# A change to a kernel

A Trainium2 kernel in raw Bass. Each change is traced through the code before it is run; then its result is given, and at the end why.

## The inputs

From the reference program:

~~~python
D_MODEL = 1024
BATCH = 1
SEQ = 512
DEPTH = 2
POOL_WIDTH = D_MODEL // 4
FOURIER_WIDTH = D_MODEL // 4
ATTN_WIDTH = D_MODEL // 2
POOL_WINDOWS = (2, 4, 8, 16)
N_POOL_GROUPS = len(POOL_WINDOWS)
POOL_GROUP_DIM = POOL_WIDTH // N_POOL_GROUPS
N_FOURIER_GROUPS = 4
FOURIER_GROUP_DIM = FOURIER_WIDTH // N_FOURIER_GROUPS
ATTN_HEADS = 4
ATTN_HEAD_DIM = ATTN_WIDTH // (2 * ATTN_HEADS)
ATTN_V_DIM = 2 * ATTN_HEAD_DIM
Q_BLOCK = 128
D_FF = 2816
IN_COLS = POOL_WIDTH + FOURIER_WIDTH + 3 * ATTN_WIDTH
NORM_EPS = 1e-6
HEAD_DIM = 64
N_HEADS_MOBA = 6
N_HEADS_DIL = 6
N_HEADS_MEM = 4
D_MOBA = N_HEADS_MOBA * HEAD_DIM
D_DIL = N_HEADS_DIL * HEAD_DIM
D_MEM = N_HEADS_MEM * HEAD_DIM
D_MIX = D_MOBA + D_DIL + D_MEM
D_IN = 4 * D_MOBA + 4 * D_DIL + 2 * D_MEM
N_MEM = 256
MOBA_BLOCK = 256
MOBA_TOPK = 3
MOBA_Q_CHUNK = 32
DIL_PATTERNS = ((128, 1), (512, 4), (2048, 16))
ROPE_THETA = 10000.0
EPS = 1e-6
_drawn_inputs = setup_inputs
def setup_inputs(seed=0):
    out = dict(first_inputs(seed))
    for name, value in second_inputs(seed + 1).items():
        if name != "x":
            out[name + "_2"] = value
    return out
def setup_inputs(seed=0):
    import zlib
    import numpy as np
    out = dict(_drawn_inputs(seed))
    spreads = {}
    factors = {'mem_2': 2.718, 'norm_g_2': 8.0, 'mem_norm_g_2': 8.0, 'qk_g_2': 8.0}
    for name, (base, spread) in spreads.items():
        noise = np.random.default_rng([zlib.crc32(name.encode()), seed]).standard_normal(out[name].shape)
        drawn = base * np.exp(spread * noise) if base else spread * noise
        out[name] = __import__('jax').numpy.asarray(drawn.astype(out[name].dtype))
    for name, factor in factors.items():
        out[name] = (out[name] * factor).astype(out[name].dtype)
    return out
~~~

## The kernel

This version passes the check below. Parts that the changes do not touch are left out, as marked.

~~~python
from contextlib import ExitStack
import math
import numpy as np
import concourse.bass as bass
from concourse import mybir
F32 = mybir.dt.float32
F32R = mybir.dt.float32r
ALU = mybir.AluOpType
ACT = mybir.ActivationFunctionType
AX_X = mybir.AxisListType.X
P = 128
D = 1024
T = 512
KB = D // P
TB = T // P
LAYERS = 2
FF = 2816
FB = FF // P
PANEL = 2048
LO_PARTS = 4
EPS = 1e-6
MASKED = -1e30
UP_PANELS = FB
DOWN_PANELS = FB // 2
FFN_PANELS = UP_PANELS + DOWN_PANELS
MIX_PANELS = 12
OUT_PANELS = 4
LAYER1_PANELS = 2 * FFN_PANELS + MIX_PANELS + OUT_PANELS
GROUPS = 8
LAYER2_PANELS = 2 * GROUPS + OUT_PANELS
BASE2 = LAYERS * LAYER1_PANELS
ALL_PANELS = BASE2 + LAYERS * LAYER2_PANELS
SPARE_PANELS = 2
DOWN_ORDER = [4, 5, 6, 7, 0, 1, 2, 3]
DONE_ORDER = [0, 1, 4, 6, 7, 5, 2, 3]
WARM = 6
X_PAIRS = [0, 4, 6, 2]
SUM_BANK = 4
MEAN_BLOCK = 3
HEADS1 = 4
UNITS1 = HEADS1 * TB
SLOPES = [2.0 ** (-8.0 * (i + 1) / HEADS1) for i in range(HEADS1)]
PAD = 8
WINDOWS = (2, 4, 8, 16)
TOE = 2 * T - P
G_FFN1, G_MIX, G_FFN2, G_POOL, G_HEAD, G_KEEP, G_LAM, NV1 = 0, 8, 16, 24, 26, 30, 31, 32
G_NORM, G_MEM, G_QK, NV2 = 0, 8, 16, 32
C_ID, C_MEAN, C_HALF, C_HEAD = range(4)
NC = 4 * P + 1
MIX_ORDER = (
# ... lines 51 to 61 left out
MIX_UNITS = [(kind, c, i % 4 if i < BEFORE1 else 2 + c, ends) for i, (kind, c, ends) in enumerate(MIX_ORDER)]
MEAN_STEPS = {UNITS1 - 4: 0, UNITS1 - 2: 1, UNITS1 + 1: 2, UNITS1 + 5: 3}
MEAN_BANKS = (2, 3, 2, 3)
FILL_STEPS = {5: 20, 7: 21, 8: 22, 9: 23, 10: 24, 11: 25}
NORM_STEPS = {UNITS1 + 1: 0, UNITS1 + 2: 1, UNITS1 + 4: 2, UNITS1 + 7: 3}
WHOLE = ("q", "k", "v")
NORMED = ("a", "f")
NU = len(MIX_UNITS)
NORMED_BEFORE = [sum(u[0] in NORMED for u in MIX_UNITS[:i]) for i in range(NU + 1)]
SPLIT_BEFORE = [sum(u[0] not in WHOLE for u in MIX_UNITS[:i]) for i in range(NU + 1)]
READY_BEFORE = [sum(u[3] is None for u in MIX_UNITS[:i]) for i in range(NU + 1)]
READY1 = READY_BEFORE[NU]
STEPS = 8
MEM_UNITS = 2 * TB
GROUP_PAIRS = GROUPS - 2
UNITS2 = MEM_UNITS + GROUP_PAIRS * TB
class Stage:
    def __init__(self, l, gi, branch):
        self.l, self.gi, self.branch = l, gi, branch
        self.memory = branch is None
        self.last = gi == GROUPS - 1
        if self.memory:
            self.every, self.widths = 1, [256] * MEM_UNITS
            self.u0, self.outs0 = UNITS2 * l, GROUPS * l
        else:
            self.every, self.widths = 2, [P * (b + 1) for b in range(TB)]
            self.u0 = UNITS2 * l + MEM_UNITS + TB * (gi - 2)
            self.outs0 = GROUPS * l + gi
LAG_ATT = 1
LAG_TR = 2
LAG_OUT = 3
LAG_Y = 4
Y_ORDER = [6, 7, 0, 1, 2, 3, 4, 5]
def lagged(here, before, s, lag):
    i = s - lag
    stage = here if i >= 0 else before
    i %= STEPS
    if stage is None or s - lag >= STEPS or i % stage.every:
        return None
    return stage, i // stage.every
def ends_group(u):
    return u % TB == TB - 1
def run_stages(l, step, producer, last=None, tail=None):
    before = None
    for gi in range(1, GROUPS):
        here = Stage(l, gi, None if gi == 1 else (gi - 2) // 3)
        produce = producer(l, gi) if gi + 1 < GROUPS else last
        for s in range(STEPS):
            step(here, before, s, produce)
        before = here
    for s in range(LAG_Y):
        step(None, before, s, tail)
# ... lines 114 to 151 left out
def build(nc, x, mem, stream, vecs, consts, dist, masks, recip, rope, out):
    ctx = ExitStack()
    with ctx:
        def sb(name, shape, dt=F32, stack=ctx):
            return stack.enter_context(nc.sbuf_tensor(name, shape, dt))
        def sem(name):
            return ctx.enter_context(nc.semaphore(name))
# ... lines 159 to 166 left out
        first.close()
        mix = ExitStack()
        q_sb = sb("q_sb", [P, HEADS1, T], F32, mix)
        k_sb = sb("k_sb", [P, HEADS1, T], F32, mix)
# ... lines 171 to 179 left out
        prob1 = sb("prob1", [P, 2, 2, T], F32, mix)
        pool = ExitStack()
        rec_sb = sb("rec_sb", [P, 2, T], F32, pool)
        apad = sb("apad", [P, 2, T + 2 * PAD], F32, pool)
        win = sb("win", [P, 2, T + 2 * PAD], F32, pool)
        pool.close()
        att1 = sb("att1", [P, 2, T], F32, mix)
        at_sb = sb("at_sb", [P, TB, T], F32, mix)
        mix.close()
        two = ExitStack()
        memn = sb("memn", [P, KB, 256], F32, two)
        vp = sb("vp", [P, TB, 2, P], F32, two)
# ... lines 192 to 196 left out
        att2 = sb("att2", [P, 2, T], F32, two)
        over = ExitStack()
        mh_hi = sb("mh_hi", [P, KB, 256], F32R, over)
        over.close()
        pt = sb("pt", [P, 2, TB, T], F32, two)
        mh_lo = sb("mh_lo", [P, KB, 256], F32R, two)
# ... lines 203 to 205 left out
        prob2 = sb("prob2", [P, 2, T], F32, two)
        two.close()
        sb("region", [P, 2 * FB * T])
        w_hi = sb("w_hi", [P, 2, PANEL], F32R)
        w_lo = sb("w_lo", [P, 2, PANEL], F32R)
        h_hi = sb("h_hi", [P, KB, T], F32R)
        h_lo = sb("h_lo", [P, KB, T], F32R)
        x_sb = sb("x_sb", [P, KB, T])
        raw = sb("raw", [P, 2, PANEL])
        cst = sb("cst", [P, NC])
        vec_sb = sb("vec_sb", [P, LAYERS * (NV1 + NV2) + KB + 8])
        v1_all = vec_sb[:, 0:LAYERS * NV1]
        v2_all = vec_sb[:, LAYERS * NV1:LAYERS * (NV1 + NV2)]
        fin_g = vec_sb[:, LAYERS * (NV1 + NV2):LAYERS * (NV1 + NV2) + KB]
        lam_sb = vec_sb[0:64, LAYERS * (NV1 + NV2) + KB:LAYERS * (NV1 + NV2) + KB + 8]
        fin_sq = sb("fin_sq", [P, KB])
        fin_g2 = sb("fin_g2", [P, KB])
        nlam_all = sb("nlam_all", [P, LAYERS])
        mem_rstd = sb("mem_rstd", [P, 256])
        scale2 = sb("scale2", [P, T])
        eps2 = sb("eps2", [P, T])
        sq = sb("sq", [P, 2, T])
        ms = sb("ms", [P, 2, T])
        guess = sb("guess", [P, 2, T])
        newt = sb("newt", [P, 2, T])
        hraw = sb("hraw", [P, 2, T])
        mx = sb("mx", [P, 2, 2])
        nmx = sb("nmx", [P, 2, 2])
        ssum = sb("ssum", [P, 2, 2])
        rsum = sb("rsum", [P, 2, 2])
        tok_rstd = sb("tok_rstd", [P, TB])
        tick = sb("tick", [P, 2])
        eps = cst[:, NC - 1:NC]
        def const(i):
            return cst[:, i * P:(i + 1) * P]
        ps = ctx.enter_context(nc.psum_tensor("ps", [P, 8, 512], F32))
        in_x = [sem(f"in_x{i}") for i in range(len(X_PAIRS))]
        in_cst = sem("in_cst")
        in_small = sem("in_small")
        in_mix = sem("in_mix")
        in_two = sem("in_two")
        raw_ready = [sem("raw_ready0"), sem("raw_ready1")]
        hi_split = sem("hi_split")
        lo_split = sem("lo_split")
        panel_done = sem("panel_done")
        x_ready = sem("x_ready")
        square_ready = sem("square_ready")
        square_sum = sem("square_sum")
        mean_ready = sem("mean_ready")
        guess_ready = sem("guess_ready")
        h_ready = sem("h_ready")
        h_hi_ready = sem("h_hi_ready")
# ... lines 258 to 287 left out
        s_oms = sem("s_oms")
        s_oraw = sem("s_oraw")
        s_oguess = sem("s_oguess")
        s_y = sem("s_y")
        h_free = sem("h_free")
        mem_sq = sem("mem_sq")
        mem_sum = sem("mem_sum")
        mem_guess = sem("mem_guess")
        mem_normed = sem("mem_normed")
        memh_ready = sem("memh_ready")
        chunk_ready = sem("chunk_ready")
        hn_in = sem("hn_in")
        hn_mm = sem("hn_mm")
        hn_ms = sem("hn_ms")
        hn_rot = sem("hn_rot")
        xs_ready = sem("xs_ready")
        turned = sem("turned")
        hn_guess = sem("hn_guess")
        hn_out = sem("hn_out")
        v_in = sem("v_in")
        v_tr = sem("v_tr")
        v_thi = sem("v_thi")
        g_in = sem("g_in")
        t_scores, t_max, t_exp, t_att, t_tr, t_thi = (
            sem(f"t_{n}") for n in ("scores", "max", "exp", "att", "tr", "thi"))
        t_rsum = sem("t_rsum")
        t_o = sem("t_o")
        t_y = sem("t_y")
        y_ready = sem("y_ready")
        stored = sem("stored")
        block = ctx.enter_context(nc.Block())
        units1 = [(h, b) for h in range(HEADS1) for b in range(TB)]
        @block.sync
        def _(sp):
            sp.dma_start(raw[:, 0, :], stream[0]).then_inc(raw_ready[0], 16)
            for i, m in enumerate(X_PAIRS):
                sp.dma_start(x_sb[:, m:m + 2, :], x.rearrange("p (k n) -> p k n", k=KB)[:, m:m + 2, :]).then_inc(in_x[i], 16)
# ... lines 325 to 331 left out
            def turn(l, gi, j):
                rot = 12 * l + 2 * (gi - 2) + j
                sp.wait_ge(xs_ready, rot + 1)
                if rot:
                    sp.wait_ge(hn_rot, rot)
                for i in range(4):
                    o, n = 32 * i, 32 * (i ^ 1)
                    sp.dma_start(hraw[o:o + 32, 1, :], xs[n:n + 32, j, :]).then_inc(turned, 16)
# ... lines 340 to 351 left out
        def _(gp):
            with gp.Fori(0, (ALL_PANELS + SPARE_PANELS) // 2) as i:
                for s in range(2):
                    for part in range(LO_PARTS):
                        if part % 2 == 0:
                            gp.wait_ge(hi_split, 4 * i + 2 * s + part // 2 + 1)
                        c = slice(PANEL // LO_PARTS * part, PANEL // LO_PARTS * (part + 1))
                        gp.tensor_tensor(w_lo[:, s, c], raw[:, s, c], w_hi[:, s, c].bitcast(F32),
                                         ALU.subtract).then_inc(lo_split, 1)
        @block.tensor
        def _(pe):
            def three(dst, l_hi, l_lo, r_hi, r_lo, first, last):
                pe.matmul(dst, l_hi, r_hi, start=first, stop=False)
                pe.matmul(dst, l_hi, r_lo, start=False, stop=False)
                return pe.matmul(dst, l_lo, r_hi, start=False, stop=last)
            def panel(p):
                pe.wait_ge(lo_split, LO_PARTS * (p + 1))
            def part(p, q):
                pe.wait_ge(lo_split, LO_PARTS * p + q + 1)
            def first_panel(n, p, s):
                part(p, 0)
                pe.wait_ge(x_ready, 8 * n + 2)
                w = [t[:, s, :].rearrange("p (k g n) -> p k g n", k=KB, g=2) for t in (w_hi, w_lo)]
                for i, k in enumerate(DONE_ORDER):
                    if i in (2, 3):
                        part(p, i)
                    pe.wait_ge(h_ready, 8 * n + i + 1)
                    for g in range(2):
                        mm = three(ps[:, g, :], w[0][:, k, g, :], w[1][:, k, g, :],
                                   h_hi[:, k, :], h_lo[:, k, :], i == 0, i == KB - 1)
                mm.then_inc(panel_done, 1)
            def square_mean(n):
                pe.wait_ge(square_sum, n + 1)
                pe.matmul(ps[:, SUM_BANK, :], const(C_MEAN), sq[:, 0, :], start=True, stop=True).then_inc(mean_ready, 1)
            def up(p, c, s, n=None):
                panel(p)
                w = [t[:, s, :].rearrange("p (k g n) -> p k g n", k=KB, g=2) for t in (w_hi, w_lo)]
                for k in range(KB):
                    if n is not None and k == MEAN_BLOCK:
                        if n == 0:
                            pe.wait_ge(in_cst, 16)
                        square_mean(n)
                    for g in range(2):
                        mm = three(ps[:, 2 * (c % 2) + g, :], w[0][:, k, g, :], w[1][:, k, g, :],
                                   h_hi[:, k, :], h_lo[:, k, :], k == 0, k == KB - 1)
                mm.then_inc(panel_done, 1)
            def down(p, d, s, F, first=False, last=False):
                panel(p)
                w = [t[:, s, :].rearrange("p (f n) -> p f n", f=2) for t in (w_hi, w_lo)]
# ... lines 401 to 410 left out
            def feed_forward(n, F, p0, odd):
                first_panel(n, p0, odd)
                up(p0 + 1, 1, 1 - odd, n)
                def two_up(i):
                    for c in range(2):
                        pe.wait_ge(gate_up_out, FB * F + 2 * i + c - 1)
                        up(p0 + 2 * i + c, c, (odd + c) % 2)
                if n == 0:
                    two_up(1)
                    pe.wait_ge(mem_sq, 2)
                    pe.matmul(ps[:, 5, 0:256], const(C_MEAN), mem_sqs[:, 0, 0:256],
                              start=True, stop=True).then_inc(mem_sum, 1)
                with pe.Fori(2 if n == 0 else 1, FB // 2) as i:
                    two_up(i)
# ... lines 425 to 427 left out
                for d in range(1, DOWN_PANELS):
                    pe.wait_ge(hid_ready, FB * F + (FB if d == DOWN_PANELS - 1 else FB - 2))
                    down(pd + d, d, (odd + d) % 2, F, last=(d == DOWN_PANELS - 1))
            def project_out(p0, odd, ready, order=range(KB), begun=(0, 0, 0, 0), frees=False):
                for j in range(OUT_PANELS):
                    for g in range(2):
# ... lines 434 to 446 left out
            def project(j, g, s, k, i):
                w = [t[:, s, :].rearrange("p (k g n) -> p k g n", k=KB, g=2) for t in (w_hi, w_lo)]
                return three(ps[:, DONE_ORDER[2 * j + g], :], w[0][:, i, g, :], w[1][:, i, g, :],
                             h_hi[:, k, :], h_lo[:, k, :], i == 0, i == KB - 1)
            def mixer1(l, n, p0):
                lo0 = NU * l
                def finish(i, mm):
                    mm.then_inc(unit_ready if MIX_UNITS[i][3] is None else panel_done, 1)
                def free_bank(i):
                    pe.wait_ge(unit_lo, lo0 + i - 3)
                def feature_major(i, j):
                    w = [t[:, (j + 1) % 2, :].rearrange("p (k g n) -> p k g n", k=KB, g=2) for t in (w_hi, w_lo)]
                    for g in range(2):
                        if i + g >= 4:
                            free_bank(i + g)
                        for k in range(KB):
                            if g == 0 and k % 2 == 0:
                                part(p0 + j, k // 2)
                            mm = three(ps[:, MIX_UNITS[i + g][2], :], w[0][:, k, g, :], w[1][:, k, g, :],
                                       h_hi[:, k, :], h_lo[:, k, :], k == 0, k == KB - 1)
                        finish(i + g, mm)
                    return i + 2
# ... lines 469 to 505 left out
                def yf(p, e, c, ts):
                    w = [t[:, e, :].rearrange("p (t n) -> p t n", t=TB) for t in (w_hi, w_lo)]
                    s = slice(256 * c + P * e, 256 * c + P * e + P)
                    for t in ts:
                        if c == 0:
                            part(p, t)
                        mm = three(ps[:, 2 + c, :], fc_hi[:, t, s], fc_lo[:, t, s],
                                   w[0][:, t, :], w[1][:, t, :], e == 0 and t == 0, e == 1 and t == TB - 1)
                    return mm
# ... lines 515 to 557 left out
                for s in range(UNITS1 + 6):
# ... lines 559 to 587 left out
                    if s in MEAN_STEPS:
# ... lines 589 to 594 left out
                        pe.matmul(ps[:, MEAN_BANKS[h], :], const(C_HEAD), sq[:, h % 2, :],
                                  start=True, stop=True).then_inc(s_osum, 1)
                    fill(s)
                project_out(p0 + MIX_PANELS, 1, lambda k: pe.wait_ge(s_y, HEADS1 * l + k - 3),
                            begun=(KB - 1, KB - 1, 0, 0), frees=True)
            def chunk_slices(s):
                return [t[:, s, :].rearrange("p (k g n) -> p k g n", k=KB, g=2) for t in (w_hi, w_lo)]
            def mem_chunk(c, p, act_hi, act_lo, width):
                w = chunk_slices(c // 2)
                for k in range(KB):
                    if c % 2 == 0 and k % 2 == 0:
                        part(p + c // 2, k // 2)
                    mm = three(ps[:, c, 0:width], w[0][:, k, c % 2, :], w[1][:, k, c % 2, :],
                               act_hi[:, k, :], act_lo[:, k, :], k == 0, k == KB - 1)
                mm.then_inc(panel_done if c % 2 else chunk_ready, 1)
            def head_mean(G, j, width):
                pe.wait_ge(hn_in, 2 * G + j + 1)
                pe.matmul(ps[:, 5 + 2 * j, 0:width], const(C_HALF), sq[:, j, 0:width],
                          start=True, stop=True).then_inc(hn_mm, 1)
            def scores(stage, u):
                b, w = u % TB, slice(0, stage.widths[u])
                c = slice(P * b, P * b + P)
                for h in range(2):
                    r = slice(64 * h, 64 * h + 64)
                    if stage.memory:
                        q, k = mq[r, u // TB, c], km[r, u // TB, w]
                    else:
                        q, k = qk[r, 0, c], qk[r, 1, w]
                    mm = pe.matmul(ps[:, h, w], q, k, start=True, stop=True)
                return mm
            def outputs(stage, u):
                kbs = 2 if stage.memory else TB
                for kb in range(kbs):
                    for h in range(2):
                        r = slice(64 * h, 64 * h + 64)
                        if stage.memory:
                            c, v = slice(0, T), vm[:, kb, u // TB, h, r]
                        else:
                            c, v = slice(P * kb, T), vp[:, kb, h, r]
                        mm = pe.matmul(ps[r, 5, c], v, pt[:, h, kb, c], start=kb == 0, stop=kb == kbs - 1)
                return mm
            def attention_step(here, before, s, produce):
# ... lines 637 to 656 left out
                if unit:
# ... lines 658 to 663 left out
                    for h in range(2):
                        for kb in range(stage.widths[u] // P):
# ... lines 666 to 668 left out
                            else:
                                dst, src = ps[:, 2 + h, P * kb:P * kb + P], att2[:, h, P * kb:P * kb + P]
                            mm = pe.transpose(dst, src, const(C_ID))
                    mm.then_inc(t_tr, 1)
                if produce:
                    produce(s)
                if here and not here.memory and s == 3:
                    pe.wait_ge(v_in, 7 * here.l + here.gi)
                    pe.wait_ge(t_y, GROUPS * here.l + here.gi)
                    for tb in range(TB):
                        mm = pe.transpose(ps[:, 5, P * tb:P * tb + P],
                                          hraw[:, 0, P * tb:P * tb + P], const(C_ID))
                    mm.then_inc(v_tr, 1)
            def pieces(p, c, bank, ks):
                w = chunk_slices(p % 2)
                for k in ks:
                    if c == 0 and k % 2 == 0:
                        part(p, k // 2)
                    mm = three(ps[:, bank, :], w[0][:, k, c, :], w[1][:, k, c, :],
                               h_hi[:, k, :], h_lo[:, k, :], k == 0, k == KB - 1)
                if KB - 1 in ks:
                    mm.then_inc(panel_done if c else chunk_ready, 1)
            def producer(l, gi):
                base = BASE2 + LAYER2_PANELS * l
                G = GROUPS * l + gi + 1
                p_gv = base + 2 * (gi + 1) + 1
                p_qk = base + 2 * (gi + 2)
                more = gi + 2 < GROUPS
                halves = [range(KB // 2), range(KB // 2, KB)]
                quarters = [range(KB // 4 * i, KB // 4 * (i + 1)) for i in range(4)]
                def mean(j):
                    pe.matmul(ps[:, 7, :], const(C_HALF), sq[:, j, :], start=True, stop=True).then_inc(hn_mm, 1)
                def step(s):
                    if gi == 1 and s == 0:
                        pieces(p_gv - 1, 1, 4, range(KB))
                    if s == 0 and not more:
                        pe.wait_ge(xs_ready, 12 * l + 2 * (gi - 1) + 1)
                    if s == 2:
                        pe.wait_ge(hn_in, 2 * G + 2)
                    if not more:
                        pieces(p_gv, s // 4, (6, 4)[s // 4], quarters[s % 4])
                    elif s < 4:
                        pieces(p_gv, s // 2, (7, 4)[s // 2], halves[s % 2])
                    else:
                        if s == 6:
                            pe.wait_ge(v_in, 7 * l + gi + 1)
                        pieces(p_qk, s // 2 - 2, (6, 4)[s // 2 - 2], halves[s % 2])
                    if s == 2:
                        if more:
                            pe.wait_ge(gate_raw, 7 * l + gi + 1)
                        mean(0)
                    if s == 3:
                        pe.wait_ge(hn_ms, 2 * G + 1)
                        mean(1)
                return step
            def stack2(l):
# ... lines 725 to 735 left out
                pe.wait_ge(square_sum, n + 1)
                mm = pe.matmul(ps[:, 6, :], const(C_MEAN), y[:, 0, :], start=True, stop=True)
                if l == 0:
                    mm = pe.matmul(ps[:, 4, :], const(C_MEAN), prob2[:, 1, :], start=True, stop=True)
                mm.then_inc(mean_ready, 1)
                mem_chunk(1, p0 + 2, h_hi, h_lo, T)
# ... lines 742 to 747 left out
                for c in range(2):
                    for tb in range(2):
                        mm = pe.transpose(ps[:, 4, 256 * tb + P * c:256 * tb + P * c + P],
                                          hraw[:, c, P * tb:P * tb + P], const(C_ID))
                mm.then_inc(v_tr, 1)
                mem_chunk(3, p0 + 2, h_hi, h_lo, T)
# ... lines 754 to 756 left out
                def tail(s):
                    if s > 3:
                        return
                    g = s // 2
                    if s == 0:
                        pe.wait_ge(t_max, UNITS2 * (l + 1))
                    for i in range(4) if s % 2 == 0 else range(4, KB - 1):
                        part(p0 + 2 * GROUPS, i // 2)
                        pe.wait_ge(y_ready, 8 * l + i + 1)
                        project(0, g, 0, Y_ORDER[i], i)
                def beside_last(s):
                    if s >= 2:
                        part(p0 + 2 * GROUPS + 1, s // 2 - 1)
                        pe.wait_ge(y_ready, 8 * l + s - 1)
                        for g in range(2):
                            project(1, g, 1, Y_ORDER[s - 2], s - 2)
# ... lines 773 to 779 left out
            pe.matmul(ps[:, 7, 0:4], newt[0:64, 0, 0:P], ms[0:64, 0, 0:4],
                      start=True, stop=True).then_inc(lam_mm, 1)
            for l in range(LAYERS):
                p0 = LAYER1_PANELS * l
# ... lines 784 to 790 left out
        def _(act):
            def split_half(s, half):
                c = slice(PANEL // 2 * half, PANEL // 2 * (half + 1))
                act.activation(w_hi[:, s, c], raw[:, s, c], ACT.Copy).then_inc(hi_split, 1)
            def split(p, s):
                act.wait_ge(raw_ready[s], 8 * (p - s) + 16)
                for half in range(2):
                    split_half(s, half)
            def split_after(p, s):
                act.wait_ge(panel_done, p + 1)
                split(p + 2, s)
            def guesses(src, width, done):
                w = slice(0, width)
                act.activation(guess[:, 0, w], src, ACT.Abs_reciprocal_sqrt, bias=eps)
                act.activation(ms[:, 0, w], src, ACT.Identity, bias=eps)
                act.drain()
                act.activation(newt[:, 0, w], guess[:, 0, w], ACT.Square).then_inc(done, 1)
            def pair_guesses(width):
                w = slice(0, width)
                act.activation(guess[:, :, w], ms[:, :, w], ACT.Abs_reciprocal_sqrt)
                act.drain()
                act.activation(newt[:, :, w], guess[:, :, w], ACT.Square).then_inc(hn_guess, 1)
            def gain1(l, at):
                return v1_all[:, NV1 * l + at:NV1 * l + at + KB]
            def gained(n, gain, last_panel=None, odd=0, h_used=False, begin=False, first_up=None):
                def square(i):
                    slot = (sq[:, 0, :], sq[:, 1, :], hraw[:, 0, :], hraw[:, 1, :],
                            ps[:, 4, :], ps[:, 6, :], ps[:, 7, :], ps[:, 5, :])[i]
                    act.activation(slot, x_sb[:, DONE_ORDER[i], :], ACT.Square).then_inc(square_ready, 1)
                def high(i):
                    m = DONE_ORDER[i]
                    act.activation(h_hi[:, m, :], x_sb[:, m, :], ACT.Copy,
                                   scale=gain[:, m:m + 1]).then_inc(h_hi_ready, 1)
# ... lines 824 to 854 left out
            def gained2(n, gain, last_panel, h_used):
                def square(i):
                    act.activation(y[:, i, :], x_sb[:, DONE_ORDER[i], :], ACT.Square).then_inc(square_ready, 1)
                def high(i):
                    m = DONE_ORDER[i]
                    act.activation(h_hi[:, m, :], x_sb[:, m, :], ACT.Copy,
                                   scale=gain[:, m:m + 1]).then_inc(h_hi_ready, 1)
# ... lines 862 to 870 left out
                for i in range(KB - 2, KB):
                    square(i)
            def feed_forward(F, p0, odd, before_two=False):
                def two_silu(i, begun=0):
                    for e in range(2):
                        if e >= begun:
                            split_after(p0 + 2 * i + e, (odd + e) % 2)
                        act.wait_ge(gate_in, FB * F + 2 * i + e + 1)
                        act.activation(hraw[:, e, :], hraw[:, e, :], ACT.Silu).then_inc(silu_ready, 1)
                two_silu(0, 1)
                if F == 0:
                    act.wait_ge(in_two, 16)
                    act.activation(mem_sqs[:], mem_sb[:], ACT.Square).then_inc(mem_sq, 1)
                    two_silu(1)
                    two_silu(2)
# ... lines 886 to 888 left out
                    act.drain()
                    act.activation(newt[:, 1, 0:256], guess[:, 1, 0:256], ACT.Square).then_inc(mem_guess, 1)
                with act.Fori(3 if F == 0 else 1, FB // 2) as i:
                    two_silu(i)
# ... lines 893 to 899 left out
            def mixer1(l, p0):
# ... lines 901 to 930 left out
                def head_bias(h):
                    if h >= 2:
                        act.wait_ge(s_max, 2 * (UNITS1 * l + TB * (h - 1)))
                    act.activation(bias[:, h % 2, :], dist_sb[:], ACT.Copy, scale=SLOPES[h]).then_inc(bias_ready, 1)
                def head_mean(h):
                    act.wait_ge(s_osum, HEADS1 * l + h + 1)
                    if h >= 2:
                        act.wait_ge(s_y, HEADS1 * l + h - 1)
                    act.activation(ms[:, h % 2, :], ps[:, MEAN_BANKS[h], :], ACT.Identity, bias=eps).then_inc(s_oms, 1)
                def head_guess(h):
                    act.drain()
                    act.activation(guess[:, h % 2, :], ms[:, h % 2, :], ACT.Abs_reciprocal_sqrt)
                    act.drain()
                    act.activation(newt[:, h % 2, :], guess[:, h % 2, :], ACT.Square).then_inc(s_oguess, 1)
                u0 = UNITS1 * l
                act.wait_ge(in_mix, 32 * l + 32)
                head_bias(0)
                act.wait_ge(unit_lo, NU * l + BEFORE1)
                for s in range(UNITS1 + 7):
                    if s - 1 in FILL_STEPS:
                        unit_high(FILL_STEPS[s - 1])
                    if s >= 6 and (s - 6) % TB == TB - 1 and s - 6 < UNITS1:
                        h = (s - 6) // TB
                        act.wait_ge(s_o, 2 * (HEADS1 * l + h + 1))
                        if h >= 2:
                            act.wait_ge(s_osum, HEADS1 * l + h - 1)
                        act.activation(sq[:, h % 2, :], ps[:, 6 + h % 2, :], ACT.Square).then_inc(s_osq, 1)
                    if s - 1 in MEAN_STEPS:
                        h = MEAN_STEPS[s - 1]
# ... lines 960 to 988 left out
                        if ends is not None:
                            split_after(p0 + ends, (ends + 1) % 2)
                    if s == 4:
                        split_after(p0 + 9, 0)
                for j in range(OUT_PANELS - 1):
                    split_after(p0 + MIX_PANELS + j, (j + 1) % 2)
            def head_norm_in(j, bank, width, gain):
                w = slice(0, width)
                g = v2_all[:, bass.ds(gain, 1)]
                act.activation(xs[:, j, w], ps[:, bank, w], ACT.Copy, scale=g)
                act.activation(sq[:, j, w], ps[:, bank, w], ACT.Square).then_inc(hn_in, 1)
            def mean_square(i, j, bank, width):
                w = slice(0, width)
                act.wait_ge(hn_mm, i + 1)
                act.activation(ms[:, j, w], ps[:, bank, w], ACT.Identity, bias=eps).then_inc(hn_ms, 1)
            def query_out(l, gi):
                G = GROUPS * l + gi
                act.wait_ge(chunk_ready, 2 * G + 1)
                act.activation(sq[:, 0, :], ps[:, 6, :], ACT.Square).then_inc(hn_in, 1)
                act.wait_ge(hn_out, G)
                act.activation(xs[:, 0, :], ps[:, 6, :], ACT.Copy,
                               scale=v2_all[:, bass.ds(NV2 * l + G_QK + 2 * gi, 1)]).then_inc(xs_ready, 1)
            def key_out(l, gi):
                p = BASE2 + LAYER2_PANELS * l + 2 * gi
                act.wait_ge(panel_done, p + 1)
                act.activation(xs[:, 1, :], ps[:, 4, :], ACT.Copy,
                               scale=v2_all[:, bass.ds(NV2 * l + G_QK + 2 * gi + 1, 1)]).then_inc(xs_ready, 1)
                act.activation(sq[:, 1, :], ps[:, 4, :], ACT.Square).then_inc(hn_in, 1)
                split(p + 2, 0)
            def second_split(l, gi):
                p = BASE2 + LAYER2_PANELS * l + 2 * gi + 1
                act.wait_ge(panel_done, p + 1)
                split(p + 2, 1)
            def attention_step(here, before, s, produce):
                if here and here.memory and s == 3:
                    act.wait_ge(gate_raw, 7 * here.l + 1)
                    act.activation(y[:, 6:8, :], y[:, 6:8, :], ACT.Silu).then_inc(g_in, 1)
                unit = lagged(here, before, s, LAG_TR)
                if unit:
                    stage, u = unit
                    b, kbs = u % TB, stage.widths[u] // P
                    act.wait_ge(t_tr, stage.u0 + u + 1)
                    if b == 0 and (u or not stage.memory):
                        act.wait_ge(t_o, stage.outs0 + u // TB)
                    if stage.memory:
                        src = ps[:, 2 + u % 2, :].rearrange("p (h k n) -> p h k n", h=2, k=2)
# ... lines 1035 to 1082 left out
            def producer(l, gi):
                return None
            def stack2(l):
# ... lines 1086 to 1112 left out
                act.drain()
                act.activation(y[:, 2:4 - l, :], att2[:, n, :], ACT.Square).then_inc(scale_guess, 1)
                act.wait_ge(panel_done, p0 + 3)
                head_norm_in(1, 1, T, qk + 3)
# ... lines 1117 to 1131 left out
            def load_memory():
                act.dma_start(memn[:].rearrange("p k n -> p (k n)"), mem).then_inc(in_two, 16)
# ... lines 1134 to 1152 left out
        def _(dve):
            rstd = guess[:, 0, :]
            def newton(width, slots=1, first=0):
                at = (slice(None), slice(first, first + slots), slice(0, width))
                dve.scalar_tensor_tensor(out=newt[at], in0=ms[at], scalar=0.5, in1=newt[at], op0=ALU.mult, op1=ALU.mult)
                dve.drain()
                dve.scalar_tensor_tensor(out=guess[at], in0=newt[at], scalar=1.5, in1=guess[at],
                                         op0=ALU.subtract, op1=ALU.mult, reverse0=True)
                dve.drain()
            def remainder(dst, src, hi):
                return dve.tensor_tensor(dst, src, hi.bitcast(F32), ALU.subtract)
            def low(n, i, gain):
                m = DONE_ORDER[i]
                dve.wait_ge(h_hi_ready, 8 * n + i + 1)
                dve.scalar_tensor_tensor(out=h_lo[:, m, :], in0=x_sb[:, m, :], scalar=gain[:, m:m + 1],
                                         in1=h_hi[:, m, :].bitcast(F32), op0=ALU.mult,
                                         op1=ALU.subtract).then_inc(h_ready, 1)
            def add_squares(n):
                dve.wait_ge(square_ready, 8 * n + KB)
                dve.tensor_tensor(sq[:], ps[:, 4:6, :], sq[:], ALU.add)
                dve.tensor_tensor(ps[:, 6:8, :], ps[:, 6:8, :], hraw[:], ALU.add)
                dve.drain()
                dve.tensor_tensor(sq[:, 0, :], ps[:, 6, :], sq[:, 0, :], ALU.add)
                dve.tensor_tensor(ps[:, 7, :], ps[:, 7, :], sq[:, 1, :], ALU.add)
                dve.drain()
                dve.tensor_tensor(sq[:, 0, :], ps[:, 7, :], sq[:, 0, :], ALU.add).then_inc(square_sum, 1)
            def add_squares2(n, weighted):
                def add(out, i, acc, w):
                    if w is None:
                        return dve.tensor_tensor(out, y[:, i, :], acc, ALU.add)
                    return dve.scalar_tensor_tensor(out=out, in0=y[:, i, :], scalar=w, in1=acc,
                                                    op0=ALU.mult, op1=ALU.add)
                for i, m in enumerate(DONE_ORDER):
                    dve.wait_ge(square_ready, 8 * n + i + 1)
                    if i == 0:
                        if weighted:
                            dve.tensor_scalar(ps[:, 4, :], y[:, 0, :], fin_sq[:, m:m + 1], None, ALU.mult)
                        dve.tensor_copy(ps[:, 6, :], y[:, 0, :])
                    else:
                        last = i == KB - 1
                        if weighted:
                            add(prob2[:, 1, :] if last else ps[:, 4, :], i, ps[:, 4, :], fin_sq[:, m:m + 1])
                        ins = add(y[:, 0, :] if last else ps[:, 6, :], i, ps[:, 6, :], None)
                    dve.drain()
                ins.then_inc(square_sum, 1)
            def update(done, scale, n=None, gain=None, lag=1):
                for i in range(KB + lag):
                    if i < KB:
                        m = DONE_ORDER[i]
                        dve.wait_ge(*done(i))
                        dve.scalar_tensor_tensor(out=x_sb[:, m, :], in0=ps[:, m, :], scalar=scale, in1=x_sb[:, m, :],
                                                 op0=ALU.mult, op1=ALU.add).then_inc(x_ready, 1)
                    if n is not None and 0 <= i - lag < KB:
                        low(n, i - lag, gain)
                if n is not None and n < 3 * LAYERS:
                    add_squares(n)
            def feed_forward(n, F, p0, o0, next_n, next_gain):
                dve.wait_ge(guess_ready, n + 1)
                newton(T)
                def two_gated(i):
                    for e in range(2):
                        dve.wait_ge(panel_done, p0 + 2 * i + e + 1)
                        c = bass.ds(2 * i + e, 1)
                        dve.tensor_tensor(hraw[:, e, :], ps[:, 2 * e, :], rstd, ALU.mult).then_inc(gate_in, 1)
                        dve.tensor_tensor(sq[:, e, :], ps[:, 2 * e + 1, :], rstd, ALU.mult).then_inc(gate_up_out, 1)
                        dve.drain()
                        dve.wait_ge(silu_ready, FB * F + 2 * i + e + 1)
# ... lines 1220 to 1222 left out
                        dve.drain()
                        remainder(hid_lo[:, c, :], sq[:, e:e + 1, :], hid_hi[:, c, :]).then_inc(hid_ready, 1)
                if n == 0:
                    two_gated(0)
# ... lines 1227 to 1254 left out
            def project_out(p0, o0, next_n=None, next_gain=None, lag=KB):
                update(lambda i: (panel_done, p0 + i // 2 + 1) if i % 2 else (out_ready, o0 + i // 2 + 1),
                       1.0, next_n, next_gain, lag)
            def pool_block(l, c):
# ... lines 1259 to 1282 left out
                dve.drain()
                remainder(m_lo[:, c, :], hraw[:, c, :], m_hi[:, c, :]).then_inc(pooled, 1)
            def mixer1(l, n, p0):
                dve.wait_ge(guess_ready, n + 1)
# ... lines 1287 to 1291 left out
                def unit_done(i):
                    kind, c, bank, ends = MIX_UNITS[i]
                    if ends is None:
                        dve.wait_ge(unit_ready, READY1 * l + READY_BEFORE[i + 1])
                    else:
                        dve.wait_ge(panel_done, p0 + ends + 1)
                def unit_whole(i):
                    kind, c, bank, ends = MIX_UNITS[i]
                    src = ps[:, bank, :]
                    unit_done(i)
                    if kind == "v":
                        ins = dve.tensor_scalar(v_sb[:, c, :], src, tok_rstd[:, c:c + 1], None, ALU.mult)
                    else:
                        ins = dve.scalar_tensor_tensor(out=(q_sb if kind == "q" else k_sb)[:, c, :], in0=src,
                                                       scalar=-0.125 if kind == "q" else 1.0,
                                                       in1=rstd, op0=ALU.mult, op1=ALU.mult)
                    ins.then_inc(unit_lo, 1)
# ... lines 1309 to 1344 left out
                for s in range(UNITS1 + 8):
# ... lines 1346 to 1376 left out
                    if s in NORM_STEPS:
# ... lines 1378 to 1385 left out
                        dve.drain()
                        remainder(h_lo[:, 4 + h, :], hraw[:, 0, :], h_hi[:, 4 + h, :]).then_inc(s_y, 1)
                project_out(p0 + MIX_PANELS, 18 * l + KB - 1, n + 1, v1_all[:, NV1 * l + G_FFN2:NV1 * l + G_FFN2 + KB], KB - 2)
            def head_root(G, width):
                dve.wait_ge(hn_guess, G + 1)
                newton(width, 2)
            def head_norm(width, scales, dst):
                w = slice(0, width)
                for j in range(2):
                    ins = dve.scalar_tensor_tensor(out=dst[:, j, w], in0=xs[:, j, w], scalar=scales[j],
                                                   in1=guess[:, j, w], op0=ALU.mult, op1=ALU.mult)
                ins.then_inc(hn_out, 1)
            def attention_step(here, before, s, produce):
# ... lines 1399 to 1420 left out
                if here and s == 4 and not here.last:
                    G = GROUPS * here.l + here.gi + 1
# ... lines 1423 to 1448 left out
                    k = TB * (here.gi - 2) + s // 2
                    dve.scalar_tensor_tensor(out=x_sb[:, k, :], in0=x_sb[:, k, :], scalar=fin_g[:, k:k + 1],
                                             in1=y[:, 5, :], op0=ALU.mult, op1=ALU.mult)
                if produce:
                    produce(s)
            def head_ms(i, j, bank):
                dve.wait_ge(hn_mm, i + 1)
                dve.tensor_tensor(ms[:, j, :], ps[:, bank, :], eps2[:], ALU.add).then_inc(hn_ms, 1)
            def producer(l, gi):
                G = GROUPS * l + gi + 1
                p_gv = BASE2 + LAYER2_PANELS * l + 2 * (gi + 1) + 1
                more = gi + 2 < GROUPS
                def rotate(j):
                    dve.wait_ge(turned, 64 * (12 * l + 2 * (gi - 1) + j + 1))
                    dve.tensor_tensor(xs[:, j, :], xs[:, j, :], rope_sb[:, 0, :], ALU.mult)
                    dve.tensor_tensor(hraw[:, 1, :], hraw[:, 1, :], rope_sb[:, 1, :], ALU.mult)
                    dve.drain()
                    dve.tensor_tensor(xs[:, j, :], xs[:, j, :], hraw[:, 1, :], ALU.add).then_inc(hn_rot, 1)
                def step(s):
                    if s == 1:
                        rotate(0)
                    if s == (2 if more else 4):
                        dve.wait_ge(chunk_ready, 2 * G + 2)
                        dve.tensor_tensor(y[:, gi - 1, :], ps[:, 7 if more else 6, :], scale2[:], ALU.mult).then_inc(gate_raw, 1)
                    if s == 3:
                        head_ms(2 * G, 0, 7)
                        rotate(1)
                    if s == (4 if more else STEPS - 1):
                        dve.wait_ge(panel_done, p_gv + 1)
                        dve.tensor_tensor(hraw[:, 0, :], ps[:, 4, :], scale2[:], ALU.mult).then_inc(v_in, 1)
                    if s == 5:
                        head_root(G, T)
                return step
            def memory_norm(l):
                for k in range(KB):
                    g = v2_all[:, bass.ds(NV2 * l + G_MEM + k, 1)]
                    dve.tensor_scalar(mh_hi[:, k, :], memn[:, k, :], g, None, ALU.mult)
                    dve.drain()
                    dve.scalar_tensor_tensor(out=mh_lo[:, k, :], in0=memn[:, k, :], scalar=g,
                                             in1=mh_hi[:, k, :].bitcast(F32), op0=ALU.mult,
                                             op1=ALU.subtract).then_inc(memh_ready, 1)
            def stack2(l):
                n = 3 * LAYERS + l
                p0 = BASE2 + LAYER2_PANELS * l
                g0 = GROUPS * l
                add_squares2(n, l == 0)
                head_root(g0, 256)
                head_norm(256, (1.0, 1.0), km)
                dve.wait_ge(mean_ready, n + 1)
                if l == 0:
                    dve.tensor_scalar(prob2[:, 1, :], ps[:, 6, :], EPS, None, ALU.add)
                    dve.drain()
                    dve.scalar_tensor_tensor(out=prob2[:, 0, :], in0=prob2[:, 1, :], scalar=EPS, in1=ps[:, 4, :],
                                             op0=ALU.mult, op1=ALU.add).then_inc(scale_in, 1)
                else:
                    dve.tensor_scalar(prob2[:, 0, :], ps[:, 6, :], EPS, None, ALU.add).then_inc(scale_in, 1)
                dve.drain()
                dve.tensor_scalar(eps2[:], prob2[:, 0, :], EPS, None, ALU.mult)
                dve.drain()
                head_ms(2 * g0 + 2, 0, 5)
                dve.wait_ge(scale_guess, l + 1)
                a, b = slice(0, 2 - l), slice(2, 4 - l)
                dve.scalar_tensor_tensor(out=y[:, b, :], in0=prob2[:, a, :], scalar=0.5, in1=y[:, b, :],
                                         op0=ALU.mult, op1=ALU.mult)
                dve.drain()
                dve.scalar_tensor_tensor(out=scale2[:], in0=y[:, 2, :], scalar=1.5, in1=att2[:, 0, :],
                                         op0=ALU.subtract, op1=ALU.mult, reverse0=True)
                if l == 0:
                    dve.scalar_tensor_tensor(out=y[:, 5, :], in0=y[:, 3, :], scalar=1.5, in1=att2[:, 1, :],
                                             op0=ALU.subtract, op1=ALU.mult, reverse0=True)
                dve.drain()
                head_ms(2 * g0 + 3, 1, 7)
                head_root(g0 + 1, T)
                head_norm(T, (0.125, 0.125), mq)
                def split_y(i):
                    k = Y_ORDER[i]
                    dve.drain()
                    if i == 0:
                        dve.wait_ge(panel_done, p0 + 2 * GROUPS)
                    dve.tensor_copy(h_hi[:, k, :], y[:, k, :])
                    dve.drain()
                    remainder(h_lo[:, k, :], y[:, k, :], h_hi[:, k, :]).then_inc(y_ready, 1)
                def beside_last(s):
                    if s >= 1:
                        split_y(s - 1)
# ... lines 1534 to 1577 left out
def blocks(w, cols):
    r, n = w.shape
    return w.reshape(r // P, P, n // cols, cols).transpose(2, 1, 0, 3).reshape(n // cols, P, -1)
def weight_stream(inp, const):
    out = np.zeros((ALL_PANELS + SPARE_PANELS, P, PANEL), np.float32)
    at = 0
    def put(panels):
        nonlocal at
        out[at:at + len(panels), :, :panels.shape[2]] = panels
        at += len(panels)
    def feed_forward(gate, up, down):
        both = np.stack([gate.reshape(D, FB, P), up.reshape(D, FB, P)], 2).reshape(D, 2 * FF)
        put(blocks(both, 2 * P))
        put(down.reshape(DOWN_PANELS, 2, P, D).transpose(0, 2, 1, 3).reshape(DOWN_PANELS, P, PANEL))
    def out_blocks(w):
        put(blocks(w.reshape(D, KB, P)[:, DONE_ORDER].reshape(D, D), 2 * P))
# ... lines 1594 to 1620 left out
def columns(v):
    return v.reshape(-1, P).T
def kernel(**inputs):
# ... lines 1624 to 1626 left out
    const = shape_constants()
# ... lines 1628 to 1648 left out
    args = [nc.dram_tensor(f"in_{k}", a.shape, mybir.dt.from_np(a.dtype), kind="ExternalInput").ap()
            for k, a in arrays.items()]
    args.append(nc.dram_tensor("out_x", (P, KB, T), F32, kind="ExternalOutput").ap())
# ... lines 1652 to 1657 left out
~~~

## The check

Each version is built for the chip and then run in the instruction-level simulator with its race detector on. The run must end, and the outputs must be finite and agree with the reference within bounds. A version can fail by a data race, a semaphore race, a deadlock, NaN or inf, wrong values, a read of memory that it has not written, or a refusal by the build. The simulator fills memory that was never written with NaN and refuses most reads of bytes that still belong to an earlier tile.

## Change 1, to the kernel above

~~~diff
--- before.py
+++ after.py
@@ -224,9 +224,15 @@
         mem_rstd = sb("mem_rstd", [P, 256])
         scale2 = sb("scale2", [P, T])
         eps2 = sb("eps2", [P, T])
+        turns = ExitStack()
+        sq_lo = sb("sq_lo", [P, 2, T], F32R, turns)
+        turns.close()
         sq = sb("sq", [P, 2, T])
         ms = sb("ms", [P, 2, T])
         guess = sb("guess", [P, 2, T])
+        turns = ExitStack()
+        sq_hi = sb("sq_hi", [P, 2, T], F32R, turns)
+        turns.close()
         newt = sb("newt", [P, 2, T])
         hraw = sb("hraw", [P, 2, T])
         mx = sb("mx", [P, 2, 2])
@@ -236,6 +242,7 @@
         tok_rstd = sb("tok_rstd", [P, TB])
         tick = sb("tick", [P, 2])
         eps = cst[:, NC - 1:NC]
+        half_r = sb("half_r", [P, P], F32R)
         def const(i):
             return cst[:, i * P:(i + 1) * P]
         ps = ctx.enter_context(nc.psum_tensor("ps", [P, 8, 512], F32))
@@ -303,6 +310,7 @@
         xs_ready = sem("xs_ready")
         turned = sem("turned")
         hn_guess = sem("hn_guess")
+        hn_lo = sem("hn_lo")
         hn_out = sem("hn_out")
         v_in = sem("v_in")
         v_tr = sem("v_tr")
@@ -697,12 +705,14 @@
                 halves = [range(KB // 2), range(KB // 2, KB)]
                 quarters = [range(KB // 4 * i, KB // 4 * (i + 1)) for i in range(4)]
                 def mean(j):
-                    pe.matmul(ps[:, 7, :], const(C_HALF), sq[:, j, :], start=True, stop=True).then_inc(hn_mm, 1)
+                    pe.wait_ge(hn_lo, 12 * l + 2 * (gi - 1) + j + 1)
+                    pe.matmul(ps[:, 7, :], half_r[:], sq_hi[:, j, :], start=True, stop=False)
+                    pe.matmul(ps[:, 7, :], half_r[:], sq_lo[:, j, :], start=False, stop=True).then_inc(hn_mm, 1)
                 def step(s):
                     if gi == 1 and s == 0:
                         pieces(p_gv - 1, 1, 4, range(KB))
                     if s == 0 and not more:
-                        pe.wait_ge(xs_ready, 12 * l + 2 * (gi - 1) + 1)
+                        pe.wait_ge(hn_in, 2 * G + 1)
                     if s == 2:
                         pe.wait_ge(hn_in, 2 * G + 2)
                     if not more:
@@ -1004,16 +1014,18 @@
             def query_out(l, gi):
                 G = GROUPS * l + gi
                 act.wait_ge(chunk_ready, 2 * G + 1)
-                act.activation(sq[:, 0, :], ps[:, 6, :], ACT.Square).then_inc(hn_in, 1)
+                act.activation(sq[:, 0, :], ps[:, 6, :], ACT.Square)
                 act.wait_ge(hn_out, G)
                 act.activation(xs[:, 0, :], ps[:, 6, :], ACT.Copy,
                                scale=v2_all[:, bass.ds(NV2 * l + G_QK + 2 * gi, 1)]).then_inc(xs_ready, 1)
+                act.activation(sq_hi[:, 0, :], ps[:, 6, :], ACT.Square).then_inc(hn_in, 1)
             def key_out(l, gi):
                 p = BASE2 + LAYER2_PANELS * l + 2 * gi
                 act.wait_ge(panel_done, p + 1)
                 act.activation(xs[:, 1, :], ps[:, 4, :], ACT.Copy,
                                scale=v2_all[:, bass.ds(NV2 * l + G_QK + 2 * gi + 1, 1)]).then_inc(xs_ready, 1)
-                act.activation(sq[:, 1, :], ps[:, 4, :], ACT.Square).then_inc(hn_in, 1)
+                act.activation(sq[:, 1, :], ps[:, 4, :], ACT.Square)
+                act.activation(sq_hi[:, 1, :], ps[:, 4, :], ACT.Square).then_inc(hn_in, 1)
                 split(p + 2, 0)
             def second_split(l, gi):
                 p = BASE2 + LAYER2_PANELS * l + 2 * gi + 1
@@ -1464,12 +1476,19 @@
                     dve.tensor_tensor(hraw[:, 1, :], hraw[:, 1, :], rope_sb[:, 1, :], ALU.mult)
                     dve.drain()
                     dve.tensor_tensor(xs[:, j, :], xs[:, j, :], hraw[:, 1, :], ALU.add).then_inc(hn_rot, 1)
+                def square_low(j):
+                    dve.wait_ge(hn_in, 2 * G + j + 1)
+                    remainder(sq_lo[:, j, :], sq[:, j, :], sq_hi[:, j, :]).then_inc(hn_lo, 1)
                 def step(s):
+                    if s == 0:
+                        square_low(0)
                     if s == 1:
                         rotate(0)
                     if s == (2 if more else 4):
                         dve.wait_ge(chunk_ready, 2 * G + 2)
                         dve.tensor_tensor(y[:, gi - 1, :], ps[:, 7 if more else 6, :], scale2[:], ALU.mult).then_inc(gate_raw, 1)
+                    if s == 2:
+                        square_low(1)
                     if s == 3:
                         head_ms(2 * G, 0, 7)
                         rotate(1)
@@ -1491,6 +1510,8 @@
                 n = 3 * LAYERS + l
                 p0 = BASE2 + LAYER2_PANELS * l
                 g0 = GROUPS * l
+                if l == 0:
+                    dve.tensor_copy(half_r[:], const(C_HALF))
                 add_squares2(n, l == 0)
                 head_root(g0, 256)
                 head_norm(256, (1.0, 1.0), km)
~~~

### Trace

1. Diff inventory, in order.
- Allocation: `sq_lo` (F32R, 4096 B per partition) opens and closes before `sq`. `sq_hi` does the same before `newt`. `half_r` adds 512 B after `tick`.
- Semaphores: `hn_lo` is new.
- PE `mean(j)`: waits on `hn_lo`, then runs two matmuls into bank 7 over `half_r`, `sq_hi` and `sq_lo`.
- PE `step`, s == 0 and not `more`: the `xs_ready` wait becomes `hn_in >= 2G+1`.
- ACT `query_out`, `key_out`: a second Square goes to `sq_hi`, and the `hn_in` increment moves onto it.
- DVE `producer`: `square_low(0)` at s=0 and `square_low(1)` at s=2.
- DVE `stack2`, l=0: `half_r` is copied from `const(C_HALF)`.

2. Which bytes alias? After `turns.close()`, the next allocation, here of the same size, starts at the same place, the idiom already used for `mh_hi` under `over`. So `sq_lo` is `sq`, and `sq_hi` is `newt`, slot for slot. `half_r` overlaps nothing.

3. Space. `region` is 90112 B. `w_hi`, `w_lo`, `h_hi`, `h_lo`, `x_sb` and `raw` make 98304. `cst` is 2052 and `vec_sb` 576. `fin_sq`, `fin_g2` and `nlam_all` are 72. `mem_rstd`, `scale2` and `eps2` are 5120. The five [2, T] buffers are 20480, the small ones 88. That is 216804 B before any alignment or unseen tensors. It already exceeds 208 KiB (212992), so the passing build cannot be reserving all of the usual 16 KiB scratch. Against 224 KiB (229376), 12572 B remain, and 512 are added. The visible sum has room, though lines 159 to 166 and `kernel` are left out.

4. Operands. `half_r` is an F32R copy made by DVE, like `h_hi` in `split_y`. `sq_hi` is an F32R ACT output read from PSUM, and `sq_lo` an F32R DVE output. Both matmul operands are F32R with 512 columns in one bank. `remainder` applies `.bitcast(F32)` to `sq_hi`. The group is start=True/stop=False, then start=False/stop=True, with nothing between the pair on PE. Legal.

5. Values. `sq` holds x² in fp32, `sq_hi` its F32R rounding, `sq_lo` the remainder. The mean is therefore half·(hi+lo). If C_HALF holds 1/64 it is exact in a reduced mantissa; `shape_constants` is left out, but a head-mean matrix over 64 rows fits. `square_low` writes over its own first input at identical addresses, element for element. No shifted overlap arises.

6. Does DVE read `const(C_HALF)` after its DMA? PE waits `in_cst` in `up` for n == 0 before `mean_ready`. DVE's `feed_forward` waits `guess_ready`, which depends on that mean. `stack2` comes much later. PE reads `half_r` only after `hn_lo`, incremented by DVE after the copy; DVE is FIFO.

7. Counts of `hn_lo`. For l=0, gi=1 the waits are 1 and 2; gi=3 gives 5 and 6; gi=6 gives 11 and 12. For l=1, gi=1 gives 13 and 14; gi=6 gives 23 and 24. DVE runs `square_low` at s=0 and s=2 of every producer, `more` or not: twelve increments per layer. Only DVE increments it. Match.

8. Is `newt` free when ACT writes `sq_hi[:, 0]`? The write follows `act.wait_ge(hn_out, G)`. At group G=2 (l=0) that needs both `head_norm` calls of `stack2`, and each follows its `head_root`, the last reader and writer of `newt`. At G=7 it needs seven, up to group 6. `key_out` has no such wait of its own, but it overwrites `xs[:, 1]`, which is also protected by the preceding `query_out` on the FIFO ACT queue. Order holds.

9. Is `sq_hi` consumed before `pair_guesses` overwrites `newt`? The second `hn_ms` needs the second `hn_mm`, which sits after both matmuls of `mean(1)`. The call's wait is in left-out lines, yet `pair_guesses` reads both `ms` slots, so it must follow that increment. By then DVE and PE have read both slots. The Newton pass at s=5 reads `newt` freshly written.

10. Reuse of `sq`: the next `query_out` writes `sq[:, 0]` before its `hn_out` wait, possibly early. It first waits `chunk_ready` for the next query. With `more`, PE finishes that chunk at s=5, after `mean(0)` at s=2 and `mean(1)` at s=3. PE matmuls complete in program order, and `mean` itself waited for the DVE writes. Both `sq_lo` accesses precede the overwrite.

11. First Square without an increment: DVE reads `sq[:, j]` after `hn_in` from the later `sq_hi` Square on the same ACT queue. The Trainium skill's ScalarE notes do not spell out completion, but its PSUM page calls the ACT queue strict FIFO. The kernel already covers an unmarked `xs` write in `head_norm_in` with the later `hn_in`, and between the two engines a semaphore sits on the last producer.

12. Bank 6. ACT now reads it last in the `sq_hi` Square, after `xs_ready`. At gi=6, G=7, PE writes bank 6 at s=0; its wait is `hn_in >= 15`, carried by that very Square. With `more`, bank 6 is next written at s=4, after `hn_in >= 2G+2` at s=2. Bank 4: the key's extra read ends before `hn_in = 2G+2`, and PE writes bank 4 from s=2 (or s=4 when not `more`). No collision.

13. Bank 7 with `more`: the gate value is read by DVE, PE waits `gate_raw`, then runs `mean(0)`. `mean(1)` waits `hn_ms`. Unchanged order.

14. Deadlock at DVE s=0? `square_low(0)` needs `query_out`, which needs the previous `head_norm`. Its position is in left-out lines of `attention_step`. `head_root` is at s=5, and PE needs the new `qk` for scores at the next stage's s=0, so a place before that `produce(0)` is natural. `rotate(0)` at s=1 already needs the same chain one step later. For gi=1, `head_norm(T, ..., mq)` is in `stack2`.

15. Deadlock at DVE s=2? `gate_raw` is incremented before `square_low(1)`, so neither PE's nor ACT's `gate_raw` wait hangs on it. `square_low(1)` needs `key_out`, whose panel at gi=1 PE makes at s=0 and otherwise in the previous stage. PE already blocks at s=2 on the same `hn_in` count, so `key_out` cannot depend on PE's s=3 work. Of `hn_lo`, PE's `mean(0)` needs only the DVE s=0 increment, and `head_ms(2 * G, 0, 7)` is at s=3, after both low parts. No cycle in the printed lines.

16. Weighing. The riskiest access is `sq_hi` laid over `newt`; it closes with `act.wait_ge(hn_out, G)` before the write and the `hn_lo`/`hn_mm`/`hn_ms` chain after it. What remains is the unseen placement in `attention_step`, where DVE now waits one step earlier. The forecast is that the version passes, with a deadlock as the leading alternative.

Verdict before the run: it passes the check (chance of passing: 82 in 100).

### Result

The version passed the check. It also gave the right result on a Trainium2 chip.

## Why change 1 passed

A near version failed with a data race:

~~~text
PsumBankConflict: PSUM bank conflict (core 0): PE WRITE(ps) and the earlier Activation READ(ps) both use PSUM bank 6, partitions 0-31, and nothing orders them: the earlier instruction is Activation instruction #937 and engine PE is only synchronized with Activation instructions through #936.
Prior Instruction I-10259 : ACT Activation out=[dt.float32r@sq_hi_set:[[1024, 128], [1, 512]]] in=[dt.float32@ps_set+3072:[[4096, 128], [1, 512]], 0, 1, 0] func=ActivationFunctionType.Square  update:S[hn_in]++1
[cut]
~~~

From that version to this one:

~~~diff
--- before.py
+++ after.py
@@ -713,5 +713,5 @@
                         pieces(p_gv - 1, 1, 4, range(KB))
                     if s == 0 and not more:
-                        pe.wait_ge(xs_ready, 12 * l + 2 * (gi - 1) + 1)
+                        pe.wait_ge(hn_in, 2 * G + 1)
                     if s == 2:
                         pe.wait_ge(hn_in, 2 * G + 2)
~~~

The easiest place to break is PSUM bank 6 in the last producer (gi = 6). There `pieces(p_gv, s // 4, (6, 4)[s // 4], quarters[s % 4])` makes PE write bank 6 at s = 0, soon after ACT has read the query from it.

Before the change, the Copy in `query_out` that increments `xs_ready` was ACT's last read of the bank, so the `xs_ready` wait was enough. The change adds a third read after it, `act.activation(sq_hi[:, 0, :], ps[:, 6, :], ACT.Square).then_inc(hn_in, 1)`. The wait `pe.wait_ge(hn_in, 2 * G + 1)` asks for 15 at l = 0 and 31 at l = 1, counts that only this Square supplies.

The near version kept the `xs_ready` wait. Its message names the Square into `sq_hi_set`, source `ps_set+3072` (6 × 512), as #937, with PE synchronized only through #936, likely the Copy. The PE instruction is not named; it is likely the first matmul of `pieces` at gi = 6.

The rule is from the message and from the Trainium skill's PSUM page: two engines on one bank and quadrant must be ordered. The page says a collision raises an error and can give wrong data. The near version on a chip is not run.

The trace in hindsight. The forecast was right. Step 12 decided it: it found the moved last read of bank 6 and the count 15 that covers it; step 16 ranked the `sq_hi` over `newt` overlay higher.

Step 15 is false in "`gate_raw` is incremented before `square_low(1)`": that holds only with `more`. At gi = 6 it comes at s = 4, after `square_low(1)` at s = 2. For PE this is harmless, since its producer waits on `gate_raw` only with `more`.

Step 4's "Both matmul operands are F32R with 512 columns" is false for `half_r`, which has 128.

Steps 3, 5, 9 and 14 rested on left-out lines or a guess: unseen tensors, the contents of C_HALF, the `pair_guesses` wait and the place of `head_norm`. The pass settles the build's space and, for the check, the deadlock doubt.

To carry over. When an added instruction reads a PSUM bank after the one whose semaphore used to free it, check that the next writer's wait still covers the new last read, for example by counting an increment carried by it or by a later compute instruction of the same engine, above all in the final iteration where the bank order differs.
